# A change to a kernel

A Trainium2 kernel in Tile. Each change is traced through the code before it is run; then its result is given, and at the end why.

## The inputs

From the reference program:

~~~python
D_MODEL = 1024
BATCH = 1
SEQ = 2048
DEPTH = 1
HEAD_DIM = 64
MIX_WIDTH = D_MODEL
ATTN_HEADS = 6
ATTN_KV_HEADS = 2
ATTN_GROUP = ATTN_HEADS // ATTN_KV_HEADS
ATTN_WIDTH = ATTN_HEADS * HEAD_DIM
ATTN_KV_WIDTH = ATTN_KV_HEADS * HEAD_DIM
WINDOW = 128
BLOCK_Q = 128
N_BUCKETS = 32
MAX_EXACT = N_BUCKETS // 2
MAX_DISTANCE = WINDOW
RWKV_HEADS = 6
RWKV_HEAD_DIM = 64
RWKV_WIDTH = RWKV_HEADS * RWKV_HEAD_DIM
D_DECAY_LORA = 32
D_AAA_LORA = 32
D_MV_LORA = 16
D_GATE_LORA = 64
RWKV_SHIFT_COLS = 3 * RWKV_WIDTH + D_DECAY_LORA + D_AAA_LORA + D_GATE_LORA
MEM_TOKENS = 256
MEM_HEADS = 4
MEM_WIDTH = MIX_WIDTH - ATTN_WIDTH - RWKV_WIDTH
IN_BASE = ATTN_WIDTH + 2 * ATTN_KV_WIDTH + RWKV_SHIFT_COLS + MEM_WIDTH
D_FF = 2816
CONV_WIDTH = 3
EPS = 1e-6
GN_EPS = 64e-5
L2_EPS = 1e-12
kernel_name = "hybrid_swa_rwkv7_memory_convffn"
~~~

The reference program's inputs, by name, type and shape:

~~~text
x: float32 [1, 2048, 1024]
mem: float32 [1, 256, 1024]
rel_bias: float32 [32, 6]
mix_norm_g: float32 [1, 1024]
w_in: float32 [1, 1024, 2176]
w_in_vres: float32 [0, 1024, 16]
attn_q_norm: float32 [1, 64]
attn_k_norm: float32 [1, 64]
attn_sinks: float32 [1, 6]
rwkv_mu: float32 [1, 1280]
rwkv_mu_vres: float32 [0, 16]
rwkv_w0: float32 [1, 384]
rwkv_w2: float32 [1, 32, 384]
rwkv_a0: float32 [1, 384]
rwkv_a2: float32 [1, 32, 384]
rwkv_v0: float32 [0, 384]
rwkv_v2: float32 [0, 16, 384]
rwkv_g2: float32 [1, 64, 384]
rwkv_k_k: float32 [1, 384]
rwkv_k_a: float32 [1, 384]
rwkv_r_k: float32 [1, 6, 64]
rwkv_ln_w: float32 [1, 384]
rwkv_ln_b: float32 [1, 384]
mem_norm_g: float32 [1, 1024]
w_mem_kv: float32 [1, 1024, 512]
mem_q_norm: float32 [1, 64]
mem_k_norm: float32 [1, 64]
w_out: float32 [1, 1024, 1024]
ffn_norm_g: float32 [1, 1024]
w_up: float32 [1, 1024, 5632]
conv_w: float32 [1, 3, 5632]
conv_b: float32 [1, 5632]
w_down: float32 [1, 2816, 1024]
~~~

## The kernel

This version passes the check below. Parts that the changes do not touch are left out, as marked.

~~~python
import heapq
import math
import re
from contextlib import ExitStack, contextmanager
import numpy as np
import concourse.bass as bass
from concourse import mybir
F32 = mybir.dt.float32
F32R = mybir.dt.float32r
I32 = mybir.dt.int32
AF = mybir.ActivationFunctionType
ALU = mybir.AluOpType
AX = mybir.AxisListType
PSUM = bass.MemoryType.PSUM
P = 128
SEQ = 2048
D = 1024
KC = D // P
NT = SEQ // P
BLK = 512
NB = SEQ // BLK
TPB = BLK // P
# ... lines 23 to 44 left out
class View:
# ... lines 46 to 49 left out
    def __getitem__(self, idx):
        idx = idx if isinstance(idx, tuple) else (idx,)
        shape, box = [], []
        for d, n in enumerate(self.shape):
            i = idx[d] if d < len(idx) else slice(None)
            if isinstance(i, slice):
# ... lines 56 to 61 left out
    def rearrange(self, pat, **kw):
        lhs, rhs = ([g.strip("()").split() for g in re.findall(r"\([^)]*\)|\S+", s)] for s in pat.split("->"))
        size = dict(kw)
        for g, n in zip(lhs, self.shape):
            free = [x for x in g if x not in size]
            for x in free:
                size[x] = n // math.prod(size[y] for y in g if y != x)
        return self._to(("rearrange", (pat,), kw), [math.prod(size[x] for x in g) for g in rhs])
    def bitcast(self, dt):
        return self._to(("bitcast", (dt,), {}), self.shape, dt=dt)
    def unsqueeze(self, i):
        return self._to(("unsqueeze", (i,), {}), self.shape[:i] + (1,) + self.shape[i:])
    def broadcast_to(self, shape):
        return self._to(("broadcast_to", (shape,), {}), shape)
    def ap(self, off, pattern):
        return self._to(("ap", (off, pattern), {}), [n for _, n in pattern])
# ... lines 78 to 84 left out
        self.pool, self.shape, self.dt, self.name, self.tag, self.bufs = pool, shape, dt, name, tag, bufs
# ... lines 86 to 92 left out
    def __init__(self, name, bufs, space=None, side=None):
        self.name, self.bufs, self.space, self.side = name, bufs, space, side
        self.rings, self.users, self.obj = {}, [], None
    def tile(self, shape, dt, name, tag=None, bufs=None):
        t = Tile_(self, shape, dt, name, tag, bufs or self.bufs)
        return View(t, (), shape, tuple((0, n) for n in shape), dt)
class Op:
    __slots__ = ("eng", "fn", "a", "k", "dur", "lat", "deps", "succ", "n", "ready", "start", "end", "low", "level", "order", "head", "boost")
class Recorder:
# ... lines 102 to 111 left out
    def pool(self, name, bufs, space=None, side=None):
# ... lines 113 to 131 left out
    def add(self, eng, fn, a, k):
# ... lines 133 to 137 left out
        for v, w in [(v, False) for v in ins] + [(v, True) for v in outs]:
            t = v.t
            o.deps.add(t.pool.op)
# ... lines 141 to 144 left out
            for p, b, pw in t.log:
                if (w or pw) and p is not o and all(x0 < y1 and y0 < x1 for (x0, x1), (y0, y1) in zip(b, box)):
                    o.deps.add(p)
# ... lines 148 to 294 left out
class Engine_:
    def __init__(self, rec, name):
        self.rec, self.name = rec, name
    def __getattr__(self, fn):
        return lambda *a, **k: self.rec.add(self.name, fn, a, k)
# ... lines 300 to 315 left out
def cost(eng, fn, a, k):
# ... lines 317 to 338 left out
    if eng == "gpsimd":
        if k.get("op") == ALU.pow:
# ... lines 341 to 347 left out
class K:
# ... lines 349 to 351 left out
    def consts(self):
# ... lines 353 to 358 left out
        self.c = {n: c[:, o:o + w] for n, (o, w) in CST.items()}
        pp = p.tile([P, PPW], F32, name="pp")
        nc.sync.dma_start(out=pp, in_=a["pp"])
        self.pp = {n: pp[:, o:o + w] for n, (o, w) in PPC.items()}
        self.ident = self.c["ident"]
        self.mh = self.cp.tile([P, 10], F32, name="mh")
        nc.vector.memset(self.mh, -0.5)
        self.one = self.cp.tile([P, 1], F32, name="one")
        nc.vector.memset(self.one, 1.0)
    def bcast(self, tile, vec, n):
        self.nc.sync.dma_start(out=tile, in_=bass.AP(vec.tensor, 0, [[0, P], [1, n]]))
    def setup(self, p, r):
        nc, a = self.nc, self.a
        v = nc.vector
        self.lnw = p.tile([P, 384], F32, name="lnw")
        self.bcast(self.lnw, a["rwkv_ln_w"], 384)
        self.lnb = p.tile([P, 384], F32, name="lnb")
        self.bcast(self.lnb, a["rwkv_ln_b"], 384)
        self.sink = p.tile([P, 6], F32, name="sink")
        self.bcast(self.sink, a["attn_sinks"], 6)
        self.w2 = p.tile([98, 384], F32R, name="w2")
        self.a2 = p.tile([96, 384], F32R, name="a2")
        self.g2 = [p.tile([P, 384], F32R, name=f"g2{n}") for n in "hl"]
        sel = self.c["sel"]
        for dst, src, n in ((self.w2, a["w2p"], 98), (self.a2, a["a2p"], 96)):
            raw, hi, lo = [r.tile([P, 384], F32R if k else F32, name="uv", bufs=4)[0:n] for k in range(3)]
            nc.sync.dma_start(out=raw, in_=src)
            self.split_in(raw, hi, lo)
            nc.vector.tensor_scalar(out=raw, in0=hi.bitcast(F32), scalar1=sel[0:n, 0:1], scalar2=None, op0=ALU.mult)
            nc.vector.scalar_tensor_tensor(out=dst, in0=lo.bitcast(F32), scalar=sel[0:n, 1:2], in1=raw,
                                           op0=ALU.mult, op1=ALU.add)
        raw = r.tile([P, 384], F32, name="uv", bufs=4)
        nc.sync.dma_start(out=raw, in_=a["g2p"])
        self.split_in(raw, *self.g2)
        pp = self.pp
        self.nkk = p.tile([P, 3], F32, name="nkk")
        v.tensor_scalar(out=self.nkk, in0=pp["k_k"], scalar1=-1.0, scalar2=None, op0=ALU.mult)
        self.hka = p.tile([P, 3], F32, name="hka")
        v.tensor_scalar(out=self.hka, in0=pp["k_a"], scalar1=0.5, scalar2=None, op0=ALU.mult)
        self.oka = p.tile([P, 3], F32, name="oka")
        v.tensor_scalar(out=self.oka, in0=pp["k_a"], scalar1=-0.5, scalar2=1.0, op0=ALU.mult, op1=ALU.add)
        self.ha0 = p.tile([P, 3], F32, name="ha0")
        v.tensor_scalar(out=self.ha0, in0=pp["a0"], scalar1=0.5, scalar2=None, op0=ALU.mult)
        self.ga = p.tile([P, 1], F32, name="ga")
        v.scalar_tensor_tensor(out=self.ga, in0=pp["gq"], scalar=0.125, in1=pp["gk"], op0=ALU.mult, op1=ALU.mult)
        self.gm = p.tile([P, 1], F32, name="gm")
        v.scalar_tensor_tensor(out=self.gm, in0=pp["gmq"], scalar=0.125, in1=pp["gmk"], op0=ALU.mult, op1=ALU.mult)
        self.om = p.tile([P, 10], F32, name="om")
        v.tensor_scalar(out=self.om, in0=pp["mu"], scalar1=-1.0, scalar2=1.0, op0=ALU.mult, op1=ALU.add)
        self.carry = [p.tile([P, 10], F32, name=f"carry{n}") for n in range(2)]
        nc.vector.memset(self.carry[0], 0.0)
        self.rsb = p.tile([P, NT, 10], F32, name="rsb")
# ... lines 411 to 417 stand in the diff
        for t in self.S + self.ND + [self.TD] + self.X:
            nc.gpsimd.memset(t, 0.0)
    def bias_table(self, ps, p):
        nc, a, ts = self.nc, self.a, p["t"]
        rb = p["x"].tile([33, 6], F32, name="rb", bufs=1)
        nc.vector.memset(rb[32:33], 1.0)
        nc.sync.dma_start(out=rb[0:32], in_=a["rel_bias"])
        oh = p["r"].tile([33, 384], F32, name="oh", tag="bkt", bufs=4)
        nc.sync.dma_start(out=oh, in_=a["oneh"])
        t = ps.tile([P, 512], F32, name="pb", tag="ip")
        nc.tensor.matmul(t[0:6, 0:384], rb, oh, start=True, stop=True)
        s = p["r"].tile([6, 384], F32, name="bs", tag="bkt", bufs=4)
        nc.vector.tensor_copy(out=s, in_=t[0:6, 0:384])
        d = self.dp.tile([6, 384], F32, name="bias_d")
        nc.sync.dma_start(out=d, in_=s)
        ex = p["r"].tile([P, P], F32, name="ex", tag="bkt", bufs=4)
        nc.sync.dma_start(out=ex, in_=a["exch"])
        yield
        for q in range(3):
            tb = p["r"].tile([P, 2, 256], F32, name="tb", tag="ar", bufs=2)
            nc.sync.dma_start(out=tb, in_=d.ap(2 * q * 384, [[1, P], [384, 2], [1, 256]]))
            t = ps.tile([P, 512], F32, name="pb2", tag="ip")
            nc.tensor.matmul(t, ex, tb.rearrange("p h k -> p (h k)"), start=True, stop=True)
            o = p["r"].tile([P, 512], F32, name="tbo", tag="ar", bufs=2)
            nc.vector.tensor_copy(out=o, in_=t)
            self.later(self.dbias[:, q * 512:(q + 1) * 512], o)
    def split_in(self, raw, hi, lo):
        self.nc.scalar.copy(out=hi, in_=raw)
        self.nc.vector.tensor_tensor(out=lo, in0=raw, in1=hi.bitcast(F32), op=ALU.subtract)
        return hi, lo
    def piece(self, wp, src, q, n=(4, 4), raw=None, pre="w"):
        if raw is None:
            raw = wp.tile([P, 512], F32, name=pre + "raw", bufs=n[0])
        self.nc.sync.dma_start(out=raw, in_=src[:, q * 512:(q + 1) * 512])
        return self.split_in(raw, *(wp.tile([P, 512], F32R, name=pre + k, bufs=n[1]) for k in ("hi", "lo")))
    def weights(self, wp, src, n=(4, 4), pre="w"):
        return [self.piece(wp, src, q, n, None, pre) for q in range(2)]
    def later(self, o, i):
        self.nc.sync.dma_start(out=o, in_=i)
    def rms(self, xt, xp, junk):
        nc = self.nc
        ss = xp.tile([P, 1], F32, name="ss", bufs=4)
        nc.scalar.activation(out=junk, in_=xt, func=AF.Square, accum_out=ss)
        nc.vector.tensor_scalar(out=ss, in0=ss, scalar1=1.0 / D, scalar2=1e-6, op0=ALU.mult, op1=ALU.add)
        rs = xp.tile([P, 1], F32, name="rs", bufs=8)
        nc.gpsimd.tensor_tensor(out=rs, in0=ss, in1=self.mh[:, 0:1], op=ALU.pow)
        return rs
    def x_rms(self, p, src):
        xt = p["x"].tile([P, D], F32, name="xt", bufs=2)
        self.nc.sync.dma_start(out=xt, in_=src)
        return self.rms(xt, p["x"], self.tp.tile([P, D], mybir.dt.bfloat16, name="vt", tag="vt", bufs=1))
    def first(self, p, ps, hh, hl):
        nc = self.nc
        g = p["r"].tile([P, 32, 32], F32, name="g0", tag="nb", bufs=1).rearrange("p a b -> p (a b)")
        self.bcast(g, self.a["mix_norm_g"], D)
        for t in range(TPB):
            xt = (p["x"].tile([P, D], F32, name="xt", bufs=2) if t < 2 else
                  p["r"].tile([P, 12, P], F32, name="x0", tag="gmk", bufs=2)
                  .rearrange("p a b -> p (a b)")[:, 0:D])
            nc.sync.dma_start(out=xt, in_=self.a["x"][t * P:(t + 1) * P])
            rs = self.rms(xt, p["x"], self.tp.tile([P, D], mybir.dt.bfloat16, name="vt", tag="vt", bufs=1))
            nc.vector.scalar_tensor_tensor(out=xt, in0=xt, scalar=rs, in1=g, op0=ALU.mult, op1=ALU.mult)
            for q in range(2):
                tp = ps.tile([P, 512], F32, name="tp", tag="ip")
                for k in range(4):
                    kc = 4 * q + k
                    nc.tensor.transpose(tp[:, k * P:(k + 1) * P], xt[:, kc * P:(kc + 1) * P], self.ident)
                k, c = slice(4 * q, 4 * q + 4), slice(t * P, (t + 1) * P)
                self.split_in(tp.rearrange("p (k t) -> p k t", k=4), hh[:, k, c], hl[:, k, c])
    def x_bcast(self, p, ps, rss):
        n = len(rss) * P
        tp = ps.tile([P, 512], F32, name="tps", tag="ip")
        for t, rs in enumerate(rss):
            self.nc.tensor.transpose(tp[:, t * P:(t + 1) * P], rs.broadcast_to([P, P]), self.ident)
        bc = p["x"].tile([P, BLK], F32, name="xb", bufs=1)[:, :n]
        self.nc.scalar.copy(out=bc, in_=tp[:, :n])
# ... lines 494 to 505 left out
    def proj(self, ps, w, hh, hl, tag):
        out = ps.tile([P, 512], F32, name="mm", tag=tag)
        with self.rec.group():
            for kc in range(KC):
                s = slice((kc % 4) * P, (kc % 4 + 1) * P)
                wh, wl = w[kc // 4]
                self.mm3(out, wh[:, s], wl[:, s], hh[:, kc], hl[:, kc], kc == 0, kc == KC - 1)
        return out
    def stats(self, ps, sq, out):
# ... lines 515 to 518 left out
        self.nc.vector.reduce_sum(out=out, in_=tp.rearrange("p (t h d) -> p t h d", t=n, h=2), axis=AX.X)
# ... lines 520 to 525 left out
    def memory(self, p, ps):
        nc, a, ts, rp = self.nc, self.a, p["t"], p["r"]
        dv, rec = nc.vector, self.rec
        rec.boost = BOOST
        hs = []
        for q in range(4):
# ... lines 532 to 540 left out
            sq = rp.tile([P, 768], F32, name="mq", tag="ar", bufs=2)[:, 0:512] if q else rp.tile([P, 512], F32, name="ma", tag="bk", bufs=1)
            nc.scalar.activation(out=sq, in_=raw.rearrange("p k t -> p (k t)"), func=AF.Square)
            if q:
                dv.tensor_tensor(out=acc, in0=acc, in1=sq, op=ALU.add)
# ... lines 545 to 547 left out
        def product(c):
# ... lines 549 to 551 left out
            for kc in range(KC):
                q, k = kc // 2, kc % 2
                s = slice((kc % 4) * P, (kc % 4 + 1) * P)
# ... lines 555 to 561 left out
                nc.tensor.matmul(st[:, t:t + 1], acc[:, k * 256 + t * P:k * 256 + (t + 1) * P], self.one, start=k == 0, stop=k == 1)
        r = rp.tile([P, 2], F32, name="mr", tag="mst0", bufs=1)
        dv.tensor_scalar(out=r, in0=st[:, 0:2], scalar1=1.0 / D, scalar2=1e-6, op0=ALU.mult, op1=ALU.add)
        rs = rp.tile([P, 2], F32, name="ms", tag="mst1", bufs=1)
        nc.gpsimd.tensor_tensor(out=rs, in0=r, in1=self.mh[:, 0:2], op=ALU.pow)
        bc = self.x_bcast(p, ps, [rs[:, t:t + 1] for t in range(2)])
        for c in range(4):
            o = os_[c] if c < 2 else product(c)
            if c > 1:
                vs.append(rp.tile([P, 256], F32, name="mr", tag="bkt", bufs=4))
            dv.tensor_tensor(out=km[:, c] if c < 2 else vs[-1], in0=o, in1=bc, op=ALU.mult)
        rec.boost = 0
        yield
        r2s = []
        for c in range(2):
            sq = rp.tile([P, 256], F32, name="msq", tag="ar", bufs=2)
            nc.scalar.activation(out=sq, in_=km[:, c], func=AF.Square)
            s = rp.tile([P, 2, 2], F32, name="mst", tag=f"mst{c}", bufs=1)
            self.stats(ps, sq, s)
            r2s.append(s)
            tp = ps.tile([P, 512], F32, name="tpm", tag="ip")
            for t in range(2):
                nc.tensor.transpose(tp[:, t * P:(t + 1) * P], vs[c][:, t * P:(t + 1) * P], self.ident)
            v = rp.tile([P, 256], F32, name="mv", tag="bkt", bufs=4)
            dv.tensor_copy(out=v, in_=tp[:, :256])
            self.later(self.dvm[:, :, c * P:(c + 1) * P], v.rearrange("p (t c) -> p t c", t=2))
        yield
        for c in range(2):
            bc = self.spread(p, ps, self.rstd2(p, r2s[c], 2, True, "m"), 2)
            k = km[:, c]
            dv.scalar_tensor_tensor(out=k, in0=k, scalar=self.gm, in1=bc[:, :256], op0=ALU.mult, op1=ALU.mult)
            for i, r in enumerate(self.halves(ts, k, 256)):
                self.later(self.dkm[i, c], r.bitcast(F32))
    def load_kv(self, kv):
        nc = self.nc
        self.bias = kv.tile([P, 6, 256], F32, name="bias")
        nc.sync.dma_start(out=self.bias.rearrange("p h k -> p (h k)"), in_=self.dbias)
        km = kv.tile([P, 2, 2, 2, 256], F32R, name="km")
        for r in range(2):
            nc.sync.dma_start(out=km[64 * r:64 * r + 64].bitcast(F32).rearrange("p a b c k -> p (a b c) k"),
                                in_=self.dkm.rearrange("a b (c d) k -> d (a b c) k", d=64))
        self.km = km
        self.vm = kv.tile([P, 2, 256], F32, name="vm")
        nc.sync.dma_start(out=self.vm, in_=self.dvm)
    def rstd2(self, p, sums, n, mean, sfx=""):
        nc = self.nc
        s = p["t"].tile([P, TPB, 2], F32, name="s2" + sfx, bufs=2)
        if mean:
            nc.vector.tensor_scalar(out=s[:, :n], in0=sums, scalar1=1.0 / 64, scalar2=1e-6, op0=ALU.mult, op1=ALU.add)
        else:
            nc.vector.tensor_scalar(out=s[:, :n], in0=sums, scalar1=1e-24, scalar2=None, op0=ALU.max)
        r = p["t"].tile([P, TPB, 2], F32, name="r2" + sfx, bufs=2)
        nc.gpsimd.tensor_tensor(out=r[:, :n], in0=s[:, :n], in1=self.mh[:, 0:2 * n].rearrange("p (a b) -> p a b", b=2),
                                op=ALU.pow)
        return r
    def rsqrt(self, pool, x, n):
        dv = self.nc.vector
        i = pool.tile([P, n], I32, name="rq_i", bufs=2)
        y = pool.tile([P, n], F32, name="rq_y", bufs=2)
        t = pool.tile([P, n], F32, name="rq_t", bufs=2)
        h = pool.tile([P, n], F32, name="rq_h", bufs=2)
        dv.tensor_scalar(out=i, in0=x.bitcast(I32), scalar1=1, scalar2=None, op0=ALU.logical_shift_right)
        dv.tensor_scalar(out=y.bitcast(I32), in0=i, scalar1=-1.0, scalar2=float(0x5F3759DF), op0=ALU.mult, op1=ALU.add)
        dv.tensor_scalar(out=h, in0=x, scalar1=-0.5, scalar2=None, op0=ALU.mult)
        for _ in range(3):
            dv.tensor_tensor(out=t, in0=h, in1=y, op=ALU.mult)
            dv.tensor_tensor(out=t, in0=t, in1=y, op=ALU.mult)
            dv.scalar_tensor_tensor(out=y, in0=t, scalar=1.5, in1=y, op0=ALU.add, op1=ALU.mult)
        return y
    def spread(self, p, ps, r2, n):
        nc = self.nc
        w = p["t"].tile([P, TPB, P], F32, name="wide", tag="vt", bufs=1)
        nc.vector.tensor_copy(out=w[:, :n].rearrange("p t (h d) -> p t h d", h=2),
                              in_=r2[:, :n].unsqueeze(3).broadcast_to([P, n, 2, 64]))
        bc = ps.tile([P, 512], F32, name="bc", tag="ip")
        for t in range(n):
            nc.tensor.transpose(bc[:, t * P:(t + 1) * P], w[:, t], self.ident)
        return bc
    def ip(self, p, ps, side, x_done):
        nc, a, tc = self.nc, self.a, self.tc
        seq = [(b, c) for b in range(NB) for c in ORDER]
        posts = {}
        hh = p["h"].tile([P, KC, BLK], F32R, name="hh")
        hl = p["h"].tile([P, KC, BLK], F32R, name="hl")
        def x_trans(b):
            for kc in range(KC):
                xk = self.x_scale(p, a["xT"][kc * P:(kc + 1) * P, b * BLK:(b + 1) * BLK], bcs[b], self.pp["gx"][:, kc:kc + 1])
                self.split_in(xk, hh[:, kc], hl[:, kc])
        bcs, rss = {}, []
        def ahead(g, q):
            if g + 1 < len(seq):
                w.setdefault(g + 1, []).append(self.piece(p["w"], a["w_ip"][seq[g + 1][1]], q, WB))
        mem, bt = self.memory(p, ps), self.bias_table(ps, p)
        next(mem)
        self.first(p, ps, hh, hl)
        self.setup(p["p1"], p["r"])
        w = {0: self.weights(p["w"], a["w_ip"][seq[0][1]], WB)}
        n = len(ORDER)
        self.ones_row(p)
        for g, (b, c) in enumerate(seq):
            k = g % n
            if g < 9:
                next(mem if g < 2 else bt, None)
            ahead(g, 0)
            if 8 <= k < 12 and b + 1 < NB:
                t = (b + 1) * TPB + k - 8
                rss = rss * (k > 8) + [self.x_rms(p, a["x"][t * P:(t + 1) * P])]
            if k == 13 and b + 1 < NB:
                bcs[b + 1] = self.x_bcast(p, ps, rss)
            o = self.proj(ps, w.pop(g), hh, hl, "mm" if g % 2 or b == NB - 1 else "po")
            ahead(g, 1)
            for q in (g - 2, g - 1):
                if q in posts:
                    next(posts[q], None)
            posts[g] = self.post(b, c, o, p, ps)
            next(posts[g], None)
            if k == n - 1 and b + 1 < NB:
                x_trans(b + 1)
                if b + 2 == NB:
                    x_done()
            side(g)
        for q in (len(seq) - 2, len(seq) - 1, len(seq) - 1):
            next(posts[q], None)
    def halves(self, pool, x, n=BLK):
        return self.split_in(x, *(pool.tile([P, BLK], F32R, name=s, bufs=1)[:, :n] for s in ("qhi", "qlo")))
    def post(self, b, c, o, p, ps):
        nc, a, dv, ts = self.nc, self.a, self.nc.vector, p["t"]
# ... lines 689 to 696 left out
        if CH_R <= c <= CH_L:
# ... lines 698 to 704 left out
            nc.scalar.copy(out=new, in_=o[:, BLK - 1:BLK])
            s = ts.tile([P, BLK], F32, name=name, bufs=2)
            dv.scalar_tensor_tensor(out=s[:, 1:], in0=o[:, 0:BLK - 1], scalar=mu, in1=r1[:, 1:], op0=ALU.mult, op1=ALU.add)
            dv.scalar_tensor_tensor(out=s[:, 0:1], in0=old, scalar=mu, in1=r1[:, 0:1], op0=ALU.mult, op1=ALU.add)
        if c == CH_L:
            nc.scalar.activation(out=s[0:32], in_=s[0:32], func=AF.Tanh)
            nc.scalar.activation(out=s[64:128], in_=s[64:128], func=AF.Tanh, scale=0.5)
            dv.tensor_scalar(out=s[64:128], in0=s[64:128], scalar1=0.5, scalar2=0.5, op0=ALU.mult, op1=ALU.add)
            hi, lo = self.halves(ts, s)
            c = slice(b * BLK, (b + 1) * BLK)
# ... lines 715 to 719 left out
            nc.scalar.copy(out=self.lo[0:32], in_=hi[32:64].bitcast(F32))
            dv.tensor_copy(out=self.lo[32:64], in_=lo[32:64].bitcast(F32))
            nc.scalar.copy(out=self.lo[64:96], in_=hi[32:64].bitcast(F32))
            return
        if CH_K <= c < CH_V:
# ... lines 725 to 736 left out
            s2 = self.rstd2(p, stat(sq), TPB, False)
            yield
            bc = self.spread(p, ps, s2, TPB)
            dv.scalar_tensor_tensor(out=s, in0=s, scalar=self.nkk[:, j:j + 1], in1=bc, op0=ALU.mult, op1=ALU.mult)
            store(self.drk, 3 + j, s)
            dv.scalar_tensor_tensor(out=th, in0=th, scalar=1.0, in1=s, op0=ALU.add, op1=ALU.mult)
# ... lines 743 to 750 left out
        elif c == CH_KA:
# ... lines 752 to 756 left out
            s2 = self.rstd2(p, stat(sq), TPB, True)
            yield
            bc = self.spread(p, ps, s2, TPB)
# ... lines 760 to 764 left out
        elif CH_V <= c < CH_L or c == CH_VA:
            if c == CH_VA:
                j = 3
                s = ts.tile([P, BLK], F32, name="sh", bufs=2)
                nc.scalar.copy(out=s, in_=o)
# ... lines 770 to 774 left out
            if j < 3:
                heads = lambda x: x.rearrange("p (t h d) -> p t h d", t=TPB, h=2)
                mean = ts.tile([P, TPB, 2], F32, name="vm", bufs=2)
                dv.reduce_sum(out=mean, in_=heads(tp), axis=AX.X)
                dv.tensor_scalar(out=mean, in0=mean, scalar1=1.0 / 64, scalar2=None, op0=ALU.mult)
                dv.tensor_tensor(out=heads(vt), in0=heads(tp), in1=mean.unsqueeze(3).broadcast_to([P, TPB, 2, 64]),
                                 op=ALU.subtract)
                bv = ts.tile([P, BLK], F32, name="sh", bufs=2)
                dv.tensor_tensor(out=bv.rearrange("p (t h d) -> p t h d", t=TPB, h=2),
                                 in0=tp.rearrange("p (t h d) -> p t h d", t=TPB, h=2),
                                 in1=self.bon[:, t0:t0 + TPB, 2 * j:2 * j + 2].unsqueeze(3).broadcast_to([P, TPB, 2, 64]),
                                 op=ALU.mult)
                bt = bv.rearrange("p (t c) -> p t c", t=TPB)
                dv.tensor_tensor(out=bt, in0=bt, op=ALU.add,
                                 in1=self.lnb[:, j * P:(j + 1) * P].unsqueeze(1).broadcast_to([P, TPB, P]))
                self.later(self.dbv[b * BLK:(b + 1) * BLK, j * P:(j + 1) * P].rearrange("(t p) c -> p t c", p=P), bt)
            else:
                nc.scalar.copy(out=vt, in_=tp)
            self.later(self.dv[b * BLK:(b + 1) * BLK, j * P:(j + 1) * P].rearrange("(t p) c -> p t c", p=P),
                       vt.rearrange("p (t c) -> p t c", t=TPB))
        else:
# ... lines 796 to 804 left out
            dv.tensor_scalar(out=sb[:, :, 2 * i:2 * i + 2], in0=stat(sq), scalar1=1.0 / 64, scalar2=1e-6,
                             op0=ALU.mult, op1=ALU.add)
            if i == 4:
                nc.gpsimd.tensor_tensor(out=sb, in0=sb,
                                        in1=self.mh[:, 0:10].unsqueeze(1).broadcast_to([P, TPB, 10]), op=ALU.pow)
    def load_a(self, i, p):
        nc, at = self.nc, p["a"]
# ... lines 812 to 829 left out
        nc, rp = self.nc, p["r"]
# ... lines 831 to 834 left out
        nc, rp = self.nc, p["r"]
# ... lines 836 to 842 left out
        nc, rp = self.nc, p["r"]
# ... lines 844 to 848 left out
    def attention(self, p, ps):
        nc, dv, at = self.nc, self.nc.vector, p["a"]
        small = lambda name, n: at.tile([P, n], F32, name=name, bufs=2)
        va = None
        for i in range(NT):
# ... lines 854 to 858 left out
            def logits(out, c, hh, ks, lo):
                for w in range(2):
                    nc.tensor.matmul(out[:, lo:], q[:, hh, c], ks(w), start=w == 0, stop=w == 1,
                                     skip_group_check=True)
            def window(hh):
                lg = at.tile([P, 3, 256], F32, name="lg", bufs=3)
                for js in ((0, 1), (2,)):
                    pl = ps.tile([P, 512], F32, name="pl", tag="ip")
                    for j in js:
                        o = pl[:, (j % 2) * 256:(j % 2 + 1) * 256]
                        logits(o, j, hh, lambda w: kt[:, lo // P:, 2 * w + hh], lo)
                        dv.scalar_tensor_tensor(out=lg[:, j, lo:], in0=o[:, lo:],
                                                scalar=self.rsb[:, i, 2 * j + hh:2 * j + hh + 1],
                                                in1=self.bias[:, j + 3 * hh, lo:], op0=ALU.mult, op1=ALU.add)
                m, nm, es, den = (small(n, 3) for n in ("m", "nm", "es", "den"))
                dv.reduce_max(out=m, in_=lg[:, :, lo:], axis=AX.X)
                sk = self.sink[:, 3 * hh:3 * hh + 3]
# ... lines 876 to 882 left out
                dv.tensor_tensor(out=den, in0=den, in1=es, op=ALU.add)
# ... lines 884 to 888 left out
            def values(hh, lg, po):
                for w in ws:
# ... lines 891 to 894 left out
                    nc.scalar.copy(out=pt[:, :384], in_=tp[:, :384])
                    nc.tensor.matmul(po[64 * hh:64 * hh + 64, :384], vts[w][:, 64 * hh:64 * hh + 64], pt[:, :384],
                                     start=w == ws[0], stop=w == 1, skip_group_check=True)
            def memory(j):
# ... lines 899 to 903 left out
                dv.reduce_max(out=mm, in_=pl.rearrange("p (h k) -> p h k", h=2), axis=AX.X)
# ... lines 905 to 913 left out
            def mem_values(j, e, pm):
# ... lines 915 to 920 left out
                nc.scalar.copy(out=pt, in_=tp)
# ... lines 922 to 927 left out
            def finish(o, n, first):
                cat = at.tile([P, 3, P], F32, name="cat", bufs=1)
                nc.scalar.copy(out=cat[:, :n], in_=o[:, :n * P].rearrange("p (j t) -> p j t", j=n))
# ... lines 931 to 948 left out
    def rwkv_front(self, i, p, ps, st):
        nc, dv = self.nc, self.nc.vector
        rp = p["r"]
# ... lines 952 to 957 left out
        dv.tensor_scalar(out=sg, in0=sg, scalar1=0.5, scalar2=0.5, op0=ALU.mult, op1=ALU.add)
# ... lines 959 to 965 left out
        nc.scalar.activation(out=em, in_=pcv, func=AF.Exp, scale=-1.0)
        gam = rp.tile([P, 2, 3], F32, name="gam", bufs=5)
        f["gam"] = gam
        el = rp.tile([P, 3], F32, name="el", bufs=3)
        dv.tensor_copy(out=el, in_=ep[:, :, 1, 64])
        dv.tensor_tensor(out=gam[:, 0], in0=ep[:, :, 0, 64], in1=em[:, :, 1, 0], op=ALU.mult)
        if "gam" in st:
            dv.tensor_tensor(out=st["gam"][:, 1], in0=st["el"], in1=em[:, :, 0, 0], op=ALU.mult)
        st["gam"], st["el"] = gam, el
        f["e"] = ep, em
        return f
    def rwkv_front_g(self, i, f, p, ps, st):
        nc, dv = self.nc, self.nc.vector
        rp = p["r"]
        ep, em = f.pop("e")
        rr = st["rr", i]
        f["ar"] = ar = rp.tile([P, 3, 2, 2, 64], F32, name="ar", bufs=2)
        bk = rp.tile([P, 3, 2, 2, 64], F32, name="bk", bufs=1)
        rv = rr.rearrange("p (q j) (c t) -> p q j c t", q=4, c=2)
        for c in range(2):
            dv.tensor_tensor(out=ar[:, :, c, 0], in0=rv[:, 1, :, c], in1=ep[:, :, c, 0:64], op=ALU.mult)
            dv.tensor_tensor(out=ar[:, :, c, 1], in0=rv[:, 0, :, c], in1=ep[:, :, c, 1:65], op=ALU.mult)
            dv.scalar_tensor_tensor(out=bk[:, :, c, 0], in0=rv[:, 3, :, c], scalar=-0.5, in1=em[:, :, c, 1:65],
                                    op0=ALU.mult, op1=ALU.mult)
            dv.tensor_tensor(out=bk[:, :, c, 1], in0=rv[:, 2, :, c], in1=em[:, :, c, 1:65], op=ALU.mult)
        f["gm"] = gm = rp.tile([P, 12, P], F32, name="gmk", bufs=2)
        mk = self.c["mask"].unsqueeze(1).broadcast_to([P, 3, P])
        for c in range(2):
            gv = gm[:, 6 * c:6 * c + 6].rearrange("p (j h) t -> p h j t", h=2)
            pgs = [ps.tile([P, 512], F32, name="pg", tag="f") for _ in range(2)]
            for j in range(3):
                for hh in range(2):
                    nc.tensor.matmul(pgs[hh][:, j * P:(j + 1) * P],
                                     bk[64 * hh:64 * hh + 64, j, c].rearrange("p a t -> p (a t)"),
                                     ar[64 * hh:64 * hh + 64, j, c].rearrange("p a t -> p (a t)"), start=True, stop=True)
            for hh in range(2):
                dv.tensor_tensor(out=gv[:, hh], in0=pgs[hh][:, :384].rearrange("p (a b) -> p a b", a=3), in1=mk,
                                 op=ALU.mult)
        f["bkt"] = []
        for c in range(2):
            bkt = rp.tile([P, 384], F32, name="bkt", bufs=4)
            f["bkt"].append(bkt)
            tp = ps.tile([P, 512], F32, name="tpb", tag="f")
            for j in range(3):
                nc.tensor.transpose(tp[:, j * P:(j + 1) * P], bk[:, j, c].rearrange("p a t -> p (a t)"), self.ident)
            nc.scalar.copy(out=bkt, in_=tp[:, :384])
        nbd = self.dp.tile([24, 1024], F32, name=f"nbd{i}")
        for q in range(2):
            nc.sync.dma_start(out=nbd[12 * q:12 * q + 12].rearrange("y (s t) -> s y t", s=32),
                              in_=gm[32 * q:32 * q + 32, :, 32 * q:32 * q + 32])
        nb = rp.tile([96, 32, 32], F32, name="nb", bufs=1)
        nc.sync.dma_start(out=nb.rearrange("y s t -> y (s t)"),
                          in_=nbd.ap(0, [[0, 4], [1024, 24], [1, 1024]]))
        nd = self.ND[0]
        for g in range(4):
            dv.tensor_copy(out=nd[32 * g:32 * g + 32, :, 32 * g:32 * g + 32], in_=gm[0:32, g:12:4, 32:64])
        x = rp.tile([96, 8, 32], F32, name="xinv", bufs=2)
        nc.scalar.copy(out=x, in_=self.c["x0"][0:96].rearrange("p (j t) -> p j t", j=8))
        tmp = rp.tile([96, 8, 32], F32, name="xtmp", bufs=1)
        for s in range(31):
            nj, w = s // 4 + 1, 31 - s
            dv.tensor_tensor(out=tmp[:, :nj, :w], in0=x[:, :nj, s:s + 1].broadcast_to([96, nj, w]),
                            in1=nb[:, s:s + 1, s + 1:].broadcast_to([96, nj, w]), op=ALU.mult)
            dv.tensor_tensor(out=x[:, :nj, s + 1:], in0=x[:, :nj, s + 1:], in1=tmp[:, :nj, :w], op=ALU.add)
        xbd = self.dp.tile([96, 256], F32, name=f"xbd{i}")
        nc.sync.dma_start(out=xbd, in_=x.rearrange("p j t -> p (j t)"))
        f["xbd"] = xbd
    def rwkv_front_b(self, i, f, p, ps, st):
        nc, dv = self.nc, self.nc.vector
        rp, xbd = p["r"], f["xbd"]
        xa = rp.tile([P, 6, 32], F32, name="xa", bufs=2)
        for g in range(4):
            nc.sync.dma_start(out=xa[g:P:4], in_=xbd.ap(6144 * g, [[32, 32], [1024, 6], [1, 32]]))
        f["xt"] = xt = self.X[i % 2]
        for q in range(2):
            for g in range(4):
                nc.scalar.copy(out=xt[32 * q:32 * q + 32, g:12:4, 32 * q:32 * q + 32], in_=xa[32 * g:32 * g + 32, 3 * q:3 * q + 3])
        xT = rp.tile([P, 3, 32], F32, name="xT", bufs=2)
        dv.transpose(out=xT.rearrange("p a b -> p (a b)"), in_=xa[:, 0:3].rearrange("p a b -> p (a b)"))
        nd, td = self.ND[0], self.TD
        p1 = ps.tile([P, 512], F32, name="p1", tag="ch")
        for k in range(3):
            for r in (slice(0, 64), slice(64, 128)):
                nc.tensor.matmul(p1[r, k * 32:(k + 1) * 32], nd[r, k, r], xT[r, k], start=True, stop=True)
        for g in range(4):
            r = slice(32 * g, 32 * g + 32)
            nc.scalar.copy(out=td[r, :, r], in_=p1[r, 0:96].rearrange("p (k t) -> p k t", k=3))
        px = ps.tile([P, 512], F32, name="px", tag="ch")
        for k in range(3):
            for r in (slice(0, 64), slice(64, 128)):
                nc.tensor.matmul(px[r, k * 32:(k + 1) * 32], td[r, k, r], xa[r, 3 + k], start=True, stop=True)
        for g in range(4):
            r = slice(32 * g, 32 * g + 32)
            nc.scalar.copy(out=xt[0:32, g:12:4, 32:64], in_=px[r, 0:96].rearrange("p (k t) -> p k t", k=3))
    def rwkv_chain(self, i, f, p, ps, st):
        nc, dv = self.nc, self.nc.vector
        rp = p["r"]
        f["uv"] = st["uv", i]
        y = rp.tile([P, 384], F32, name="y", bufs=1)
        for c in range(2):
            n = 2 * i + c
            S, Sn = self.S[n % 2], self.S[(n + 1) % 2]
            uv, gm, ar, bkt = f["uv"][c], f["gm"][:, 6 * c:6 * c + 6], f["ar"], f["bkt"][c]
            xt, qa = f["xt"][:, 6 * c:6 * c + 6], rp.tile([64, 384], F32, name="qa", bufs=1)
            pq = ps.tile([P, 512], F32, name="pq", tag="ch")
            for h in range(6):
# ... lines 1072 to 1079 stand in the diff
            for h in range(6):
                r = 64 * (h % 2)
                nc.tensor.matmul(pu[r:r + 64, h * 64:(h + 1) * 64], xt[:, h], qa[:, h * 64:(h + 1) * 64],
                                 start=True, stop=True)
            for hh in range(2):
                v = lambda t, r: t[r:r + 64, :384].rearrange("p (j h d) -> p h j d", j=3, h=2)[:, hh]
                nc.scalar.copy(out=v(uv, 0), in_=v(pu, 64 * hh))
            if n < 2 * NT - 1:
                pS = ps.tile([P, 512], F32, name="pS", tag="ch")
                for h in range(6):
                    r = 64 * (h % 2)
# ... lines 1091 to 1101 stand in the diff
                                 uv[r, h * 64:(h + 1) * 64], start=False, stop=True, skip_group_check=True)
            nc.scalar.copy(out=y[64 * c:64 * c + 64], in_=pq[64:128, :384])
        f["y"] = y
    def rwkv_norm(self, i, f, p, ps, st):
        nc, dv = self.nc, self.nc.vector
        rp = p["r"]
        (lgd, bv), y = st["lr", i], f["y"]
        v6 = lambda t: t.rearrange("p (h d) -> p h d", h=6)
        sq = rp.tile([P, 384], F32, name="ysq", bufs=1)
        nc.scalar.activation(out=sq, in_=y, func=AF.Square)
        s2 = rp.tile([P, 6], F32, name="s2", bufs=3)
        dv.reduce_sum(out=s2, in_=v6(sq), axis=AX.X)
        dv.tensor_scalar(out=s2, in0=s2, scalar1=1.0 / 64, scalar2=64e-5, op0=ALU.mult, op1=ALU.add)
        s3 = self.rsqrt(rp, s2, 6)
        for h in range(6):
            d = slice(64 * h, 64 * h + 64)
            dv.scalar_tensor_tensor(out=y[:, d], in0=y[:, d], scalar=s3[:, h:h + 1], in1=self.lnw[:, d],
                                    op0=ALU.mult, op1=ALU.mult)
        dv.tensor_tensor(out=y, in0=y, in1=bv, op=ALU.add)
        pg = ps.tile([P, 512], F32, name="pgt", tag="ch")
        for k in range(2):
            nc.tensor.matmul(pg[:, :384], lgd, self.g2[k], start=k == 0, stop=k == 1)
        dv.tensor_tensor(out=y, in0=y, in1=pg[:, :384], op=ALU.mult)
        tp = ps.tile([P, 512], F32, name="tpy", tag="ch")
        for j in range(3):
            nc.tensor.transpose(tp[:, j * P:(j + 1) * P], y[:, j * P:(j + 1) * P], self.ident)
        cat = rp.tile([P, 384], F32, name="catb", tag="ysq", bufs=1)
        nc.scalar.copy(out=cat, in_=tp[:, :384])
        self.later(self.dcat[i][:, 3:6], cat.rearrange("p (j t) -> p j t", j=3))
    def outproj(self, p, ps):
        nc, a, dv, op = self.nc, self.a, self.nc.vector, p["o"]
        ch = op.tile([P, KC, BLK], F32R, name="ch", bufs=1)
        cl = op.tile([P, KC, BLK], F32R, name="cl", bufs=1)
        for b in range(NB):
            col = slice(b * BLK, (b + 1) * BLK)
            for kc in range(KC):
                raw = op.tile([P, TPB, P], F32, name="cr", bufs=3)
                nc.sync.dma_start(out=raw, in_=self.dcat[b * TPB:(b + 1) * TPB, :, kc, :].rearrange("t p c -> p t c"))
                self.split_in(raw.rearrange("p t c -> p (t c)"), ch[:, kc], cl[:, kc])
            ss = op.tile([P, BLK], F32, name="ss", bufs=1)
            for m in range(KC):
                xk = op.tile([P, BLK], F32, name="xk", bufs=3)
                nc.sync.dma_start(out=xk, in_=a["xT"][m * P:(m + 1) * P, col])
                o = self.proj(ps, self.weights(op, a["w_op"][m], (3, 4)), ch, cl, "mm" if m % 2 or b < OPB else "po")
                dv.tensor_tensor(out=xk, in0=o, in1=xk, op=ALU.add)
                nc.sync.dma_start(out=self.dx2[m, :, col], in_=xk)
                sq = op.tile([P, BLK], F32, name="sq", bufs=2) if m else ss
                nc.scalar.activation(out=sq, in_=xk, func=AF.Square)
                if m:
                    dv.tensor_tensor(out=ss, in0=ss, in1=sq, op=ALU.add)
            st = ps.tile([P, 512], F32, name="st2", tag="mm")
            for t in range(TPB):
                nc.tensor.matmul(st[:, t:t + 1], ss[:, t * P:(t + 1) * P], self.one, start=True, stop=True)
            s = op.tile([P, TPB], F32, name="s", bufs=2)
            dv.tensor_scalar(out=s, in0=st[:, 0:TPB], scalar1=1.0 / D, scalar2=1e-6, op0=ALU.mult, op1=ALU.add)
            r = op.tile([P, TPB], F32, name="r", bufs=2)
            nc.gpsimd.tensor_tensor(out=r, in0=s, in1=self.mh[:, 0:TPB], op=ALU.pow)
            tp = ps.tile([P, 512], F32, name="tpr", tag="mm")
            nc.tensor.transpose(tp[0:TPB, 0:P], r, self.ident)
            rt = op.tile([TPB, P], F32, name="rt", bufs=2)
            nc.scalar.copy(out=rt, in_=tp[0:TPB, 0:P])
            nc.sync.dma_start(out=self.drs[b], in_=rt)
    def combined(self, lo, hi, tile):
        dv = self.nc.vector
        b11, b12, b21, b22 = lo[:, :BLK], lo[:, BLK:], hi[:, :BLK], hi[:, BLK:]
        t1, t2, t4 = (tile() for _ in range(3))
        dv.tensor_tensor(out=t1, in0=b12, in1=b11, op=ALU.subtract)
        dv.tensor_tensor(out=t2, in0=b22, in1=t1, op=ALU.subtract)
        dv.tensor_tensor(out=b12, in0=b22, in1=b12, op=ALU.subtract)
        dv.tensor_tensor(out=t4, in0=b21, in1=t2, op=ALU.subtract)
# ... lines 1172 to 1194 left out
    def operands(self, w1, w2, src):
# ... lines 1196 to 1212 left out
        s1 = sub(a21, a22, ALU.add)
        s2 = sub(s1, a11)
        yield put(s2, w1, WA)
        yield put(s1, w1, WA)
        yield put(sub(a11, a21), w2, WBB)
        yield put(sub(a12, s2), w2, WBB)
        yield put(a22, w2, WBB)
    def seven(self, ps, w, slots, nk, use):
        x, y, z = (ps.tile([P, BLK], F32, name="u" + t, tag=t) for t in ("f", "ch", "ip"))
        for i, o in enumerate((x, z, x, y, x, y, x)):
            (wh, wl), (h, l) = next(w), slots[i]
            with self.rec.group():
                for k in range(nk):
                    s = slice(k * P, (k + 1) * P)
# ... lines 1227 to 1230 left out
    def ffn_up(self, j, slots, w1, w2, up, ps):
        nc, a, dv = self.nc, self.a, self.nc.vector
# ... lines 1233 to 1235 left out
        us = [up.tile([P, HALF + 2], F32, name="ub", bufs=UB) for _ in cs]
        for u, c in zip(us, cs):
            dv.tensor_copy(out=u[:, 0:2], in_=self.ucar[:, c])
        lo, hi = slice(2, 2 + BLK), slice(2 + BLK, 2 + HALF)
        k = {}
        def use(i, o):
            if i in (0, 2, 3):
                k[i] = up.tile([P, BLK], F32, name="kt", bufs=TB)
                nc.scalar.copy(out=k[i], in_=o)
            if i == 1:
                dv.tensor_tensor(out=us[0][:, lo], in0=o, in1=k[0], op=ALU.add)
            elif i == 4:
                dv.tensor_tensor(out=us[1][:, hi], in0=o, in1=k[3], op=ALU.add)
            elif i == 5:
                dv.tensor_tensor(out=us[0][:, hi], in0=o, in1=k[2], op=ALU.add)
            elif i == 6:
                nc.scalar.copy(out=us[1][:, lo], in_=o)
        self.seven(ps, self.operands(w1, w2, lambda i, q: a["w_up"][cs[i]][:, q * 512:(q + 1) * 512]), slots, 4, use)
        r = []
        for u, c in zip(us, cs):
# ... lines 1256 to 1258 left out
            for d in (1, 0):
                dv.scalar_tensor_tensor(out=uc, in0=u[:, d:HALF + d], scalar=cw[:, c, d:d + 1], in1=uc, op0=ALU.mult,
                                        op1=ALU.add)
# ... lines 1262 to 1264 left out
        dv.tensor_tensor(out=g, in0=g, in1=v, op=ALU.mult)
        return g
    def ffn_down(self, i, k0, nk, slots, w1, w2, ps, acc):
        lo, hi = slice(0, BLK), slice(BLK, HALF)
        m1, m2 = acc[:, i], acc[:, i + 4]
        to = [(m1[:, lo],), (m1[:, lo],), (m1[:, hi],), (m2[:, hi],), (m2[:, hi],), (m1[:, hi],), (m2[:, lo],)]
        def use(s, o):
            for c in to[s]:
                self.nc.vector.tensor_tensor(out=c, in0=o, in1=c, op=ALU.add)
        self.seven(ps, self.operands(w1, w2, lambda c, q: self.a["w_down"][i + 4 * c][:, (k0 + nk * q) * P:(k0 + nk * (q + 1)) * P]),
                   slots, nk, use)
    def feed_forward(self, ps):
# ... lines 1277 to 1300 left out
        for half in range(2):
            col = slice(half * HALF, (half + 1) * HALF)
# ... lines 1303 to 1314 left out
    def run(self):
# ... lines 1316 to 1321 left out
        self.dv = dp.tile([SEQ, 512], F32, name="dv_")
# ... lines 1323 to 1330 left out
        self.dg = [[dp.tile([7, P, BLK], F32, name=f"dg{h}_{k}") for k in range(NFC // 2)] for h in range(2)]
# ... lines 1332 to 1340 left out
            def tile(s_, shape, dt, name, tag):
                return pss[tag].tile(shape, dt, name=name, tag=tag)
# ... lines 1343 to 1376 left out
        def side(g):
            for _ in range(starts.get(g, 0)):
                next(rw, None)
            if atn and (g - 52) * 72 // 16 >= 0:
                for _ in range((g - 51) * 72 // 16 - (g - 52) * 72 // 16):
# ... lines 1382 to 1396 left out
        for _ in rw:
# ... lines 1398 to 1404 left out
        hp, rp = pool("h2", 1), pool("fr0", 1)
# ... lines 1406 to 1416 left out
def consts_np():
# ... lines 1418 to 1424 left out
    for ch in range(2):
        for j in range(65):
            t = j - 1
            for s in range(64):
                tri[64 * ch + s, 65 * ch + j] = -C0 * (float(s <= t) - float(s <= 31))
# ... lines 1430 to 1451 left out
def layout(i):
# ... lines 1453 to 1456 left out
    r["xT"], r["memT"] = r["x"].T, g["mem"].reshape(256, D).T
# ... lines 1458 to 1477 left out
    put("mu", g["rwkv_mu"][0].reshape(10, P).T)
    put("k_k", g["rwkv_k_k"][0].reshape(3, P).T)
    put("k_a", g["rwkv_k_a"][0].reshape(3, P).T)
    put("r_k", g["rwkv_r_k"][0].reshape(3, P).T)
    put("a0", g["rwkv_a0"][0].reshape(3, P).T)
    for n, k in (("gq", "attn_q_norm"), ("gk", "attn_k_norm"), ("gmq", "mem_q_norm"), ("gmk", "mem_k_norm")):
        put(n, np.tile(g[k][0], 2)[:, None])
    put("gx", np.concatenate([g["mix_norm_g"][0].reshape(KC, P).T, g["mem_norm_g"][0].reshape(KC, P).T], axis=1))
    put("gf", g["ffn_norm_g"][0].reshape(KC, P).T)
    put("cw", g["conv_w"][0].reshape(3, 2 * NFC, P).transpose(2, 1, 0))
    put("cb", g["conv_b"][0].reshape(2 * NFC, P).T)
# ... lines 1489 to 1496 left out
def kernel(**inputs):
# ... lines 1498 to 1508 left out
    return np.ascontiguousarray(np.asarray(r.results[0]["out0"]).T).reshape(1, SEQ, D)
~~~

## The check

Each version is built for the chip and then run in the instruction-level simulator with its race detector on. The run must end, and the outputs must be finite and agree with the reference within bounds. A version can fail by a data race, a semaphore race, a deadlock, NaN or inf, wrong values, a read of memory that it has not written, or a refusal by the build. The simulator fills memory that was never written with NaN and refuses most reads of bytes that still belong to an earlier tile. Tile gives a tile its slot at its first write; tiles of one tag take their slots in the order in which the code first writes them, while other ready work may be reordered; a deadlock over slots is found when the kernel is built.

## Change 1, to the kernel above

~~~diff
--- before.py
+++ after.py
@@ -411,7 +411,7 @@
         self.bon = p.tile([P, NT, 6], F32, name="bon")
     def setup_b(self, p):
         nc = self.nc
-        self.S = [p.tile([P, 3, P], F32, name=f"S{i}") for i in range(2)]
+        self.S = [p.tile([P, 3, 64], F32, name=f"S{i}") for i in range(2)]
         self.ND = [p.tile([P, 3, P], F32, name=f"ND{i}") for i in range(1)]
         self.TD = p.tile([P, 3, P], F32, name="TD")
         self.X = [p.tile([64, 12, 64], F32, name=f"X{i}") for i in range(2)]
@@ -1072,8 +1072,9 @@
                 m = P if h == 0 else 64
                 nc.tensor.matmul(pq[0:m, h * 64:(h + 1) * 64], gm[64:128, h, 0:m], uv[64:128, h * 64:(h + 1) * 64],
                                  start=h == 0, stop=False, skip_group_check=True)
-            for j in range(3):
-                nc.tensor.matmul(pq[:, j * P:(j + 1) * P], ar[:, j, c].rearrange("p a t -> p (a t)"), S[:, j],
+            for h in range(6):
+                r = slice(64 * (h % 2), 64 * (h % 2) + 64)
+                nc.tensor.matmul(pq[:, h * 64:(h + 1) * 64], ar[r, h // 2, c].rearrange("p a t -> p (a t)"), S[r, h // 2],
                                  start=False, stop=True, skip_group_check=True)
             nc.scalar.copy(out=qa, in_=pq[0:64, :384])
             pu = ps.tile([P, 512], F32, name="pu", tag="ch")
@@ -1091,11 +1092,8 @@
                     nc.tensor.matmul(pS[r:r + 64, h // 2 * 64:(h // 2 + 1) * 64], bkt[:, h * 64:(h + 1) * 64],
                                      uv[:, h * 64:(h + 1) * 64], start=True, stop=True)
                 sv = pS[:, :192].rearrange("p (j k) -> p j k", j=3)
-                for hh in range(2):
-                    r, k = slice(64 * hh, 64 * hh + 64), slice(64 * hh, 64 * hh + 64)
-                    dv.tensor_tensor(out=Sn[r, :, k], in0=sv[r], in1=S[r, :, k], op=ALU.add)
-                    dv.tensor_tensor(out=Sn[r, :, k], in0=Sn[r, :, k],
-                                     in1=f["gam"][r, c].unsqueeze(2).broadcast_to([64, 3, 64]), op=ALU.mult)
+                dv.tensor_tensor(out=Sn, in0=sv, in1=S, op=ALU.add)
+                dv.tensor_tensor(out=Sn, in0=Sn, in1=f["gam"][:, c].unsqueeze(2).broadcast_to([P, 3, 64]), op=ALU.mult)
             for h in range(6):
                 r = slice(0, P if h else 64)
                 nc.tensor.matmul(pq[64:128, h * 64:(h + 1) * 64], gm[r, h, 64:128],
~~~

### Trace

1. The diff, hunk by hunk.
 - `setup_b`: `self.S` goes from two `[P, 3, P]` tiles to two `[P, 3, 64]` tiles; SBUF shrinks by 3 × 64 × 4 = 768 bytes per partition per tile. The names `S0`, `S1` stay.
 - `rwkv_chain`, state read: three matmuls with 128 rows of contraction become six with 64 rows. They touch `pq` (tag `ch`, one bank), `ar` and `S`.
 - `rwkv_chain`, state update: four vector instructions on 64-partition halves become two on 128 partitions. They touch `pS`, `S`, `Sn` and `f["gam"]`.

2. Layout of the new `S`. Before, head h = 2j + hh occupied rows 64·hh.. and columns 64·hh.. of `S[:, j]`, and the two off-diagonal blocks stayed at zero from the memset. Now head h occupies rows 64·(h%2).. of `S[:, h // 2]`, 64 columns wide. First writer: `for t in self.S + self.ND + [self.TD] + self.X: nc.gpsimd.memset(t, 0.0)` still covers both tiles in full, whatever their shape. At n = 0 the read of `self.S[0]` therefore gets zeros, and no unwritten byte is left in it. Space falls, so no sum is needed.

3. State update. `pS[r:r + 64, h // 2 * 64:(h // 2 + 1) * 64]` with r = 64·(h%2) fills rows 0–63 with heads 0, 2, 4 and rows 64–127 with heads 1, 3, 5, in columns 0–191. So `sv = pS[:, :192]` as `[128, 3, 64]` is fully written. `dv.tensor_tensor(out=Sn, in0=sv, in1=S, op=ALU.add)` has shapes [128,3,64] on all three operands, one PSUM input and one SBUF input, fp32, all starting at partition 0. The Trainium skill allows VectorE at most one tensor input from PSUM, and here there is one.

 The second: `f["gam"][:, c]` is [128, 3], `unsqueeze(2)` gives [128, 3, 1], broadcast to [128, 3, 64]. Both SBUF inputs start in quadrant 0. It is in place on `Sn` with identical element positions, as the earlier form was. For n = 0, `S` = S0 and `Sn` = S1; for n = 1 they swap; at n = 31 the guard `n < 2 * NT - 1` skips the update. Is every `gam[:, c]` present? `gam[:, 0]` is written in its own front and `gam[:, 1]` by the following front through `st["gam"][:, 1]`; for i = 15, c = 1 the value is absent, but n = 31 is the skipped one. The removed halves read the same entries, so nothing new is needed.

4. Values of the state read. Old: `pq[:, j*128:(j+1)*128] += ar[:, j, c].T @ S[:, j]`, with S block diagonal, so columns of head 2j see rows 0–63 only and those of head 2j+1 rows 64–127 only. New: for h, `r` = rows of that half, lhsT `ar[r, h // 2, c]` is [64, 2, 64] viewed as [64, 128], rhs `S[r, h // 2]` is [64, 64], output `pq[:, h*64:(h+1)*64]` is [128, 64]. The dropped products were zeros. The algebra agrees, and both operands of each matmul start at the same partition, 0 or 64.

5. Accumulation bits. The first loop at h = 0 has `start=h == 0` and m = 128, clearing the bank's bits on all four quadrants and setting columns 0–63. For h = 1..5, m = 64, so quadrants 0 and 1 get bits on columns 64–383. The new matmuls have `start=False`: rows 0–63 accumulate in every column; rows 64–127 accumulate for h = 0 and overwrite for h ≥ 1. That is the right pattern, and each column block is written once. The bits close without fault.

6. Are the new writes safe against each other inside the array? h = 0 uses contraction rows 0–63, h = 1 rows 64–127, h = 2 rows 0–63, and so on: row tiles at 0 and 64 alternate. Each has 128 output partitions, so all of them write all four quadrants of `pq`'s single bank. `pq` is one tile, `[P, 512]` fp32 = 2048 bytes, one bank; h = 0 writes bytes 0–255 and h = 1 bytes 256–511 of the same bank.

 The Trainium skill's PSUM page says that different row tiles may not access one PSUM bank at the same time, that software has to synchronise them, and that two TensorE writes from different row tiles of one tiling mode into one bank × quadrant raise the collision error. Matmuls to distinct row groups run concurrently in the array; the TensorE page gives starts about 4 ns apart, and 64 columns stream far longer than that.

7. Does anything order them? All twelve matmuls sit on the TensorE queue. Tile gives two TensorE instructions queue order only, and that is not enough across row tiles. The columns of h = 0 and h = 1 are disjoint, but for a PSUM tile the recorder takes the whole tile as the box, so its box test (`all(x0 < y1 and y0 < x1 ...)`) adds an edge between them. An edge between two TensorE matmuls brings no wait. No instruction of another engine lies between h = 0 and h = 1 with a wait that drains the array. The completion order by program counter does not help, as it does not prevent simultaneous writes.

8. The boundary with the preceding loop has the same shape. `gm[64:128, h, 0:m]` uses row tile 64 for all six heads, so that loop alone stays on one row tile. Its matmul at h = 0 (rows 64–127, all 128 partitions of `pq`) is followed, after h = 1..5, by the new h = 0 on rows 0–63, again into all four quadrants of the same bank. Before the change the successor was a matmul over all 128 rows, which shares rows 64–127 with its predecessor and is not a second row tile beside it.

9. Do other printed places alternate row tiles? In `rwkv_front_g`, `pgs` is two tiles, one per `hh`, so rows 0–63 and 64–127 go to different banks. In `rwkv_front_b`, `p1[r, ...]` takes rows r into partitions r, so the two row tiles write different quadrants. In `pu`, `xt[:, h]` has only 64 partitions, always row tile 0. The last loop on `pq` uses rows 0–63 for h = 0 and then all 128 rows. None of these alternates disjoint row tiles into one bank × quadrant; the new loop is the only printed one that does.

10. The later reads: `nc.scalar.copy(out=qa, in_=pq[0:64, :384])` is on another engine and gets a semaphore wait on the matmuls, so it sees the finished sums if no collision occurred. `S` being overwritten as `Sn` two steps later waits on the matmuls that read it, since the write covers the whole tile and so overlaps what they read.

11. Weighing. Shapes, first writes, bits, gains and algebra all close. The remaining fault is the pairing in `pq`: h even on rows 0–63 and h odd on rows 64–127, adjacent on TensorE, same bank, same four quadrants, nothing between them. It recurs in each of the 32 chain steps, beginning at n = 0. The expected first failure is a PSUM bank conflict between two TensorE writes, reported as a race. Left over is the chance that the simulator treats TensorE writes as serial, in which case the version would give correct values.

Verdict before the run: it fails with a data race (chance of passing: 17 in 100).

### Result

The version failed with a data race.

~~~text
PsumBankConflict: PSUM bank conflict (core 0): PE WRITE(pq_2727) and the earlier PE WRITE(pq_2727) both use PSUM bank 3, partitions 0-31, and nothing orders them: the earlier instruction is PE instruction #1043 and engine PE is only synchronized with PE instructions through #1005. PSUM collision: two Tensor Engine matmuls from different row tiles (stationary operands at SBUF partitions 64 and 0, tiling mode 64x128) write the same PSUM bank quadrant (partitions 0-127 and 0-127) without ordering. The PE array runs different row tiles of one tiling mode concurrently; on trn2 this is NRT error 1004 (PSUM_COLLISION) at 4 or more fp32 columns per matmul and silently wrong sums at 1-2 columns.
Prior Instruction I-2728 :  PE Matmult wait:S[DMAHW0_49]>=272 out=[dt.float32@pq_2727_set:[[512, 128], [1, 64]]] in=[dt.float32@uv_1538_set+24576:[[384, 64], [1, 64]], dt.float32@gmk_1376_set+98304:[[1536, 64], [1, 128]]] start_tensor_calc=True stop_tensor_calc=False tile_size=(64, 128) tile_position=(64, 0) 
Current Instruction I-2737 :  PE Matmult out=[dt.float32@pq_2727_set:[[512, 128], [1, 64]]] in=[dt.float32@S0_112_set:[[192, 64], [1, 64]], dt.float32@ar_1335_set:[[768, 64], [1, 128]]] start_tensor_calc=False stop_tensor_calc=True tile_size=(64, 128) tile_position=(0, 0) 
~~~

## Trying a fix

Step 8 found this boundary, steps 6 and 7 the alternation. Prior I-2728, PE #1043, is the `gm` matmul for h = 0 at `tile_position=(64, 0)`; I-2737 is the new h = 0 at (0, 0). PE is synchronized only through #1005. Row tile 64 must complete first.

~~~diff
--- before.py
+++ after.py
@@ -1072,10 +1072,11 @@
                 m = P if h == 0 else 64
                 nc.tensor.matmul(pq[0:m, h * 64:(h + 1) * 64], gm[64:128, h, 0:m], uv[64:128, h * 64:(h + 1) * 64],
-                                 start=h == 0, stop=False, skip_group_check=True)
-            for h in range(6):
-                r = slice(64 * (h % 2), 64 * (h % 2) + 64)
-                nc.tensor.matmul(pq[:, h * 64:(h + 1) * 64], ar[r, h // 2, c].rearrange("p a t -> p (a t)"), S[r, h // 2],
-                                 start=False, stop=True, skip_group_check=True)
-            nc.scalar.copy(out=qa, in_=pq[0:64, :384])
+                                 start=h == 0, stop=h % 2 == 0, skip_group_check=True)
+            for hh in (1, 0):
+                r, e = slice(64 * hh, 64 * hh + 64), 320 + 64 * hh
+                for h in range(hh, 6, 2):
+                    nc.tensor.matmul(pq[:, h * 64:(h + 1) * 64], ar[r, h // 2, c].rearrange("p a t -> p (a t)"),
+                                     S[r, h // 2], start=False, stop=True, skip_group_check=True)
+                nc.scalar.copy(out=qa[:, :e], in_=pq[0:64, :e])
             pu = ps.tile([P, 512], F32, name="pu", tag="ch")
             for h in range(6):
~~~

The `gm` loop and the odd heads share row tile 64. The first copy into `qa` waits for them and reads the columns that the even heads then write, so row tile 0 waits for ScalarE. The second copy refreshes columns 0–319; columns 320–383 already hold head 5. No tile is added. The main risk is the read in mid-accumulation; the kernel already adds to `pq` after a stop. Chance of passing: 84 in 100.

The patched version passed the check.

The run confirms that `nc.scalar.copy(out=qa[:, :e], in_=pq[0:64, :e])` orders row tile 64 before row tile 0; the patched version was not run on a chip. The patch cures the fault and keeps compact `S`, the 64-row matmuls and the merged update. It gives up any overlap of even heads with odd ones and adds a ScalarE copy per step. `stop=h % 2 == 0` was not tested alone.

## Why change 1 failed

The rule is the PSUM page's in the Trainium skill: different row tiles of one tiling mode may not write one bank × quadrant at once, and TensorE queue order does not separate them. Before the change `ar[:, j, c]` and `S[:, j]` contracted over all 128 rows, so no second 64-row tile stood beside the first. A chip is likely harmed too: the page measured error 1004 at 4 or more fp32 columns, and 64 are written here.

The trace in hindsight. Steps 6 to 8 decided it. Step 11's "The remaining fault is the pairing in `pq`: h even on rows 0–63 and h odd on rows 64–127" is false as the whole fault: the reported pair lies at step 8's boundary. The even/odd pairing is likely a conflict too, but was not reported; the patch orders both. Step 10's "two steps later" is false: `Sn` at n + 1 is `S` of n, one step later. The result settles step 11's doubt: TensorE writes from different row tiles are not treated as serial.

To carry over. When a full-row matmul is split over row tiles, check every pair of different row tiles of one tiling mode that write one PSUM bank and share a quadrant, including the matmuls already issued into that tile: queue order on TensorE does not separate them.
